# A change to a kernel

A Trainium2 kernel in raw Bass. Each change is traced through the code before it is run; then its result is given, and at the end why.

## The inputs

From the reference program:

~~~python
D_MODEL = 1024
BATCH = 1
SEQ = 256
DEPTH = 2
N_HEADS = 16
N_KV_GROUPS = 2
HEADS_PER_GROUP = N_HEADS // N_KV_GROUPS
HEAD_DIM = 64
N_KV_PARTS = 6
N_BRANCH = 3
L_CMP = 32
STRIDE_CMP = 16
L_SLC = 64
N_SEL = 16
WINDOW = 512
Q_CHUNK = 64
CONV_WIDTH = 31
FFN_HIDDEN = -(-(8 * D_MODEL) // (3 * 256)) * 256
EPS = 1e-6
NEG = -1e30
FORCE = 1e9
DEPTH_2 = 1
N_MEM = 256
D_MIX = D_MODEL
ML_HEADS = 4
ML_DH = D_MIX // 2 // ML_HEADS
ML_W = ML_HEADS * ML_DH
ML_CHUNK = 64
CONV_W = 4
FX_HEADS = 8
FX_DH = (D_MIX - ML_W) // FX_HEADS
FX_W = FX_HEADS * FX_DH
Q_BLOCK = 128
X_HEADS = 4
X_DH = D_MODEL // X_HEADS
D_FF = 4 * D_MODEL
IN_SIZES = (2 * ML_W, ML_W, ML_W, ML_HEADS, ML_HEADS, FX_W, FX_W, FX_W, FX_HEADS)
IN_COLS = 4 * ML_W + 2 * ML_HEADS + 3 * FX_W + FX_HEADS
_drawn_inputs = setup_inputs
def setup_inputs(seed=0):
    out = dict(first_inputs(seed))
    for name, value in second_inputs(seed + 1).items():
        if name != "x":
            out[name + "_2"] = value
    return out
def setup_inputs(seed=0):
    import zlib
    import numpy as np
    out = dict(_drawn_inputs(seed))
    spreads = {}
    factors = {'a_ln_b': 3.12,
     'cmp_pos_k': 8.0,
     'b_norm': 4.921,
     'ml_conv_b_2': 8.0,
     'ml_b_i_2': 64.0,
     'ml_b_f_2': 34.936,
     'fx_b_f_2': 26.168,
     'ln_x_2': 5.077,
     'ln_mem_2': 3.583}
    for name, (base, spread) in spreads.items():
        noise = np.random.default_rng([zlib.crc32(name.encode()), seed]).standard_normal(out[name].shape)
        drawn = base * np.exp(spread * noise) if base else spread * noise
        out[name] = __import__('jax').numpy.asarray(drawn.astype(out[name].dtype))
    for name, factor in factors.items():
        out[name] = (out[name] * factor).astype(out[name].dtype)
    return out
~~~

## The kernel

This version passes the check below. Parts that the changes do not touch are left out, as marked.

~~~python
from contextlib import ExitStack
import concourse.bass as bass
from concourse import mybir
F32 = mybir.dt.float32
F32R = mybir.dt.float32r
ACT = mybir.ActivationFunctionType
ALU = mybir.AluOpType
AX = mybir.AxisListType
P = 128
S, D = 256, 1024
TT = S // P
KT = D // P
EPS = 1e-6
NEG = -1e30
TAPS, TAPS2 = 31, 4
# ... lines 16 to 18 left out
HEADS, GROUPS, DH = 16, 2, 64
NCMP = 15
MLH, MLD = 4, 128
FXH = 8
XH = 4
# ... lines 24 to 30 stand in the diff
VECS = [("a_norm", 8), ("a_pw1_b", 16), ("a_dw_b", 8), ("a_ln_g", 8), ("a_ln_b", 8),
        ("kv_norm", 8), ("b_norm", 8), ("ffn_norm", 16), ("final_norm", 8), ("ln1_2", 8),
        ("ml_conv_b_2", 8), ("ln_x_2", 8), ("ln_mem_2", 8), ("ln2_2", 8)]
CONV, FFN0, NSA, FFN1, MID, IN2, MEM, CROSS, FF, LAST = range(10)
def build_kernel(nc, a, out):
    col, n = {}, 0
    for name, rows in VECS:
        col[name] = n
# ... lines 39 to 41 left out
    with ctx:
        def sb(name, shape, dt=F32):
            return ctx.enter_context(nc.sbuf_tensor(name, shape, dt))
        def halves(name, shape):
            return sb(name + "_hi", shape, F32R), sb(name + "_lo", shape, F32R)
        def sem(name):
            return ctx.enter_context(nc.semaphore(name))
        raw = [sb(f"raw{i}", [P, SLOT]) for i in range(RAWS)]
# ... lines 50 to 52 left out
        xn = halves("xn", [P, KT, S])
        ffa = halves("ffa", [P, 4, S])
        act = sb("act", [P, 7184])
        actf = act[:, :]
        PAD = TAPS - 1
# ... lines 58 to 64 left out
        ident = sb("ident", [P, P])
        ones = sb("ones", [P, P])
        mean_w = sb("mean_w", [P, P])
        vecT = sb("vecT", [P, P])
        tapT = sb("tapT", [P, KT, TAPS + TAPS2])
# ... lines 70 to 80 left out
        ptf = pt[:, :, :].rearrange("p a b -> p (a b)")
# ... lines 82 to 98 left out
        bank = [ctx.enter_context(nc.psum_tensor(f"bank{i}", [P, 512], F32)) for i in range(8)]
        def weights_of(i):
            return pt[:, i % 4, :] if i % 4 < 2 else scaled[:, i % 4 - 2, :]
        def scores_of(i):
            return soft[:, i % 4, :] if i % 4 < 3 else gain_row[:, 0:800]
        vecs = ptf[:, 0:P]
# ... lines 105 to 115 stand in the diff
        k2 = vf[:, 0:1024].rearrange("p (g b k) -> p g b k", g=GROUPS, b=2)
        vtok = vf[:, 1024:1536].rearrange("p (t b c) -> p t b c", t=TT, b=2)
        memk = actf[:, 0:2048].rearrange("p (f m) -> p f m", m=S)
        memv = actf[:, 2048:4096].rearrange("p (t c) -> p t c", t=TT)
        MLV = MLD + 1
        mlv = actf[:, 4096:4096 + TT * MLH * MLV].rearrange("p (t h c) -> p t h c", t=TT, c=MLV)
        mlo = actf[:, 5136:6160].rearrange("p (t c) -> p t c", t=TT)
        fxv = actf[:, 6160:7184].rearrange("p (t c) -> p t c", t=TT)
        row = scaled[0:FXH, :, :].rearrange("p a b -> p (a b)").rearrange("p (r t) -> p r t", t=S)
        memraw = actf[:, 0:2048].rearrange("p (t n) -> p t n", t=TT)
# ... lines 126 to 128 left out
        NSA_PIECES = [slice(256, 271), slice(0, 128), slice(128, 256),
                      slice(272, 287), slice(288, 544), slice(544, 800)]
        raw_loaded = [sem(f"raw_loaded{i}") for i in range(RAWS)]
# ... lines 132 to 139 left out
        small_loaded = sem("small_loaded")
        mem_loaded = sem("mem_loaded")
        gains_loaded = sem("gains_loaded")
        last_gain_loaded = sem("last_gain_loaded")
        xn_hi = sem("xn_hi")
# ... lines 145 to 150 stand in the diff
        o_hi = sem("o_hi")
        gates_copied = sem("gates_copied")
        out_stored = sem("out_stored")
        pool_step = sem("pool_step")
        consts_built = sem("consts_built")
# ... lines 156 to 162 left out
        xn_ready = sem("xn_ready")
        acc_done = sem("acc_done")
        out_ready = sem("out_ready")
        pre_turned = sem("pre_turned")
        pre_copied = sem("pre_copied")
# ... lines 168 to 175 stand in the diff
        squared = sem("squared")
        squares_summed = sem("squares_summed")
        halved = sem("halved")
        std_ready = sem("std_ready")
        normed = sem("normed")
# ... lines 181 to 307 left out
        def splitter(emit):
            at = [0]
# ... lines 310 to 329 left out
        def h_count(k, t):
            return TT * h_order.index(k) + t + 1
# ... lines 332 to 335 left out
        def tok(t):
            return slice(P * t, P * t + P)
        block = ctx.enter_context(nc.Block())
        vec_loads, tap_loads = [], []
        for name, rows in VECS:
            s = a[name]
            vec_loads.append((vecs[col[name]:col[name] + rows, :],
                              s.rearrange("(k p) -> k p", p=P) if len(s.shape) == 1 else
                              s.rearrange("a (k p) -> (a k) p", p=P)))
        tap_loads.append((taps[0:TAPS, :], a["a_dw_w"][0]))
        tap_loads.append((taps[TAPS:TAPS + TAPS2, :], a["ml_conv_w_2"][0]))
        for b, name in enumerate(("cmp_pos_k", "cmp_pos_v")):
            for g in range(2):
                tap_loads.append((pos[:, P * b + DH * g:P * b + DH * g + DH], a[name]))
        pool_loads, act_loads, sp_loads = vec_loads[0:3], vec_loads[3:9], vec_loads[9:]
        @block.sync
        def _(sp):
# ... lines 353 to 358 stand in the diff
                    if is_split[last]:
# ... lines 360 to 365 stand in the diff
                    for dst, src in sp_loads:
                        sp.dma_start(dst, src).then_inc(vecs_loaded_sp, 16)
                    for dst, src in tap_loads:
                        sp.dma_start(dst, src).then_inc(taps_loaded, 16)
            for t in range(TT):
                sp.wait_ge(out_ready, t + 1)
                sp.dma_start(out[0].rearrange("(t p) n -> p t n", p=P)[:, t, :],
                             scaled[:, t, :]).then_inc(out_stored, 16)
            sp.wait_ge(out_stored, 32)
        @block.gpsimd
        def _(pool):
            nc.gpsimd.memset(ident[:, :], 0.0).then_inc(pool_step, 1)
# ... lines 378 to 380 left out
            nc.gpsimd.affine_select(out=ident[:, :], in_=ident[:, :], compare_op=ALU.not_equal, fill=1.0,
                                    base=0, pattern=[[-1, P]], channel_multiplier=1).then_inc(consts_built, 1)
            for dst, src in pool_loads:
                pool.dma_start(dst, src).then_inc(vecs_loaded_pool, 16)
            def root(k):
                for t in range(TT):
                    c = TT * k + t
                    pool.wait_ge(ss_ready, c + 1)
                    nc.gpsimd.tensor_scalar(msq[:, c:c + 1], ssq[:, c:c + 1], EPS, None,
                                            ALU.add).then_inc(ms_ready, 1)
# ... lines 391 to 406 left out
            def mask(m, pattern, base, step):
                nc.gpsimd.affine_select(out=m, in_=m, compare_op=ALU.is_ge, fill=NEG, base=base,
                                        pattern=pattern, channel_multiplier=step).then_inc(consts_built, 1)
# ... lines 410 to 420 left out
            for i in range(HEADS):
                slope = 2.0 ** (-8.0 * (i + 1) / HEADS)
                nc.gpsimd.tensor_scalar(biases[:, i, 0:3 * P], dist8[:, :], slope, None, ALU.mult)
                nc.gpsimd.tensor_scalar(biases[:, i, 3 * P:3 * P + 32],
                                        dist8c[:, :, :].rearrange("p a b -> p (a b)"), slope, None,
                                        ALU.mult).then_inc(bias_built, 1)
            pool.wait_ge(h_ready, h_count(NSA, 0))
            nc.gpsimd.memset(ptf[:, 0:2 * 32 * 2 * NCMP], 0.0).then_inc(window_zero, 1)
# ... lines 429 to 431 left out
            nc.gpsimd.tensor_scalar(den[:, 4, :], den[:, 3, :], 1.0 / MLD, EPS, ALU.mult,
                                    ALU.add).then_inc(ml_ms, 1)
# ... lines 434 to 438 left out
        def _(sc):
            for dst, src in act_loads:
                sc.dma_start(dst, src).then_inc(vecs_loaded, 16)
            def split(c, m):
                sc.wait_ge(raw_loaded[c % RAWS], loads_through(c))
# ... lines 444 to 446 left out
                nc.scalar.activation(split_slot[m % SPLITS][0][:, 0:n], raw[c % RAWS][:, 0:n],
                                     ACT.Copy).then_inc(split_hi, 1)
            through = splitter(split)
            def squares(k, src, ready, together=False):
                idx = turning.index(k) if k in turning else None
                def diagonal(t):
# ... lines 453 to 455 left out
                    nc.scalar.activation(root_diag[:, t, :], ident[:, :], ACT.Copy,
                                         scale=rstd[:, TT * k + t:TT * k + t + 1]).then_inc(root_diag_ready, 1)
                for t in range(TT):
                    ready(t)
                    nc.scalar.activation(scaled[:, t, :], src[:, t, :], ACT.Square, scale=D ** -0.5,
# ... lines 461 to 469 left out
            def take_hi(k, which=0):
                name, off = gains[k][which]
                for n in range(4):
                    if which == 0:
                        sc.wait_ge(turned, 4 * turning.index(k) + n + 1)
                    for kt in (2 * n, 2 * n + 1):
                        g = col[name] + off + kt
                        x = nc.scalar.activation(xn[0][:, kt, :], bank[n][:, S * (kt % 2):S * (kt % 2) + S], ACT.Copy,
                                                 scale=vecT[:, g:g + 1])
                    x.then_inc(xn_hi, 1)
                if k in stage_before and which == 0:
                    through(last_before(k) + 3)
            sc.wait_ge(consts_built, 1)
            squares(CONV, h, lambda t: sc.wait_ge(x_loaded[t], 16), together=True)
# ... lines 484 to 497 stand in the diff
                if ft >= 4:
                    sc.wait_ge(glu_done, ft - 3)
# ... lines 500 to 509 stand in the diff
            sc.dma_start(pw2_row, a["a_pw2_b"]).then_inc(small_loaded, 16)
            sc.wait_ge(pads_zero, 1)
# ... lines 512 to 528 stand in the diff
                                     ACT.Square).then_inc(squared, 1)
            sc.wait_ge(stat_done, 2)
            nc.scalar.activation(softf[:, 0:S], bank[1][:, 0:S], ACT.Sqrt, bias=eps_col[:, :]).then_inc(std_ready, 1)
            for ft in range(KT):
                sc.wait_ge(normed, ft // 2 + 1)
                nc.scalar.activation(v[:, ft, :], v[:, ft, :], ACT.Silu,
                                     bias=vecT[:, col["a_ln_b"] + ft:col["a_ln_b"] + ft + 1],
                                     scale=vecT[:, col["a_ln_g"] + ft:col["a_ln_g"] + ft + 1]
                                     ).then_inc(silu_ready, 1)
            def ffn_act(which):
                stage = f"ffn{which}"
                for ft in range(FT):
                    through(chunk_of[stage + "_in"][ft] + 2)
                    n, b = UP0[stage] + ft, slice(S * (ft % 4), S * (ft % 4) + S)
                    sc.wait_ge(up_done, n + 1)
                    nc.scalar.activation(softf[:, b], bank[ft % 4][:, 0:S], ACT.Silu).then_inc(gate_act, 1)
                    sc.wait_ge(glu_done, n + 1)
                    if ft >= 4:
                        sc.wait_ge(*freed[chunk_of[stage + "_out"][ft // 2 - 2]])
                    nc.scalar.activation(ffa[0][:, ft % 4, :], ptf[:, b], ACT.Copy).then_inc(ffa_hi, 1)
# ... lines 549 to 553 left out
            def nsa_exp(i):
                s = scores_of(i)
                sc.wait_ge(shifted, i + 1)
                for n, piece in enumerate(NSA_PIECES):
                    x = nc.scalar.activation(s[:, piece], s[:, piece], ACT.Exp, scale=-1.0,
                                             bias=nmax[:, i % 2, n:n + 1], accum_out=rsum[:, i % 2, n:n + 1])
# ... lines 560 to 563 left out
            for half in range(2):
                nc.scalar.activation(k2[DH * half:DH * half + DH, 1, :, :].rearrange("p b k -> p (b k)"),
                                     bank[5][DH:P, :], ACT.Copy).then_inc(kv_act, 1)
# ... lines 567 to 573 left out
            for b in range(4):
# ... lines 575 to 578 left out
                nc.scalar.activation(qTf[:, 512 * b:512 * b + 512], bank[Q_BANK[b]][:, :],
                                     ACT.Copy).then_inc(q_ready, 1)
                if b == 0:
# ... lines 582 to 584 left out
                    nc.scalar.activation(vcmp[:, :], bank[7][0:NCMP, P:2 * P], ACT.Copy).then_inc(kv_act, 1)
            def nsa_evac(i):
# ... lines 587 to 591 left out
                nc.scalar.activation(dst[0:NCMP, 768 + P:1024], bank[5][0:NCMP, 384:512],
                                     ACT.Copy).then_inc(pt_act, 1)
            def out_hi(pv, dst, src):
                sc.wait_ge(pv_done, pv)
                nc.scalar.activation(dst, src, ACT.Copy).then_inc(o_hi, 1)
# ... lines 597 to 609 left out
            sc.dma_start(gain_row[:, :], a["final_norm"].rearrange("(a n) -> a n", a=1)
                         .broadcast_to([P, D])).then_inc(gains_loaded, 16)
# ... lines 612 to 616 left out
            sc.dma_start(gain_row[:, :], a["ln_f_2"].rearrange("(a n) -> a n", a=1)
                         .broadcast_to([P, D])).then_inc(last_gain_loaded, 16)
# ... lines 619 to 621 left out
            for b in range(4):
                through(chunk_of["ml_qk"][b] + 2)
                sc.wait_ge(in2_done, b + 1)
                nc.scalar.activation(u[:, 2 * b:2 * b + 2, PAD:PAD + S],
                                     bank[b][:, :].rearrange("p (f t) -> p f t", f=2),
                                     ACT.Copy).then_inc(in2_act, 1)
# ... lines 628 to 635 left out
            for b in range(4):
                through(chunk_of["fx_q"][0] + b + 2)
                sc.wait_ge(in2_done, 7 + b)
                nc.scalar.activation(qTf[:, 512 * b:512 * b + 512], bank[b][:, :], ACT.Copy).then_inc(in2_act, 1)
# ... lines 640 to 646 left out
            def memory_evac(b):
# ... lines 648 to 650 left out
                nc.scalar.activation(dst, bank[XKV_BANK[b]][:, :], ACT.Copy).then_inc(xkv_act, 1)
# ... lines 652 to 657 left out
            def mlstm_exp(i):
# ... lines 659 to 661 left out
                nc.scalar.activation(w[:, S:3 * P], w[:, S:3 * P], ACT.Exp,
                                     bias=rcol[:, 1, i:i + 1]).then_inc(ml_exp, 1)
# ... lines 664 to 672 left out
            def fx_exp(i):
# ... lines 674 to 677 left out
                nc.scalar.activation(s[:, P:3 * P], s[:, P:3 * P], ACT.Exp, scale=-1.0,
                                     bias=nmax[:, i % 2, 1:2],
                                     accum_out=rsum[:, i % 2, 1:2]).then_inc(exp_done, 1)
            def fx_evac(i):
# ... lines 682 to 687 left out
                nc.scalar.activation(pt[:, i % 2, 0:3 * P], bank[6 + i % 2][:, 0:3 * P],
                                     ACT.Copy).then_inc(pt_act, 1)
# ... lines 690 to 701 left out
            for t in range(TT):
                sc.wait_ge(ml_turned, t + 1)
                nc.scalar.activation(xn[0][:, 0:MLH, tok(t)], bank[4 + t][:, :].rearrange("p (h c) -> p h c", h=MLH),
                                     ACT.Copy).then_inc(o_hi, 1)
# ... lines 706 to 715 left out
            for b in range(4):
# ... lines 717 to 721 left out
                nc.scalar.activation(qTf[:, 512 * b:512 * b + 512], bank[b][:, :], ACT.Copy).then_inc(q_ready, 1)
            def x_evac(i):
# ... lines 724 to 727 left out
                nc.scalar.activation(pt[:, i % 2, 0:512], bank[6 + i % 2][:, :], ACT.Copy).then_inc(pt_act, 1)
# ... lines 729 to 739 left out
            for g in range(D_FF // S):
# ... lines 741 to 745 left out
                sc.wait_ge(glu_done, n + 1)
                if g >= 2:
                    sc.wait_ge(*freed[chunk_of["ff_out"][g - 2]])
                nc.scalar.activation(ffa[0][:, 2 * (g % 2):2 * (g % 2) + 2, :].rearrange("p f t -> p (f t)"),
                                     ptf[:, 512 * (g % 4):512 * (g % 4) + 512], ACT.Copy).then_inc(ffa_hi, 1)
            h_squares(LAST)
        @block.vector
        def _(ve):
            links = [0]
            def link(x):
                links[0] += 1
                x.then_inc(dve_link, 1)
                ve.wait_ge(dve_link, links[0])
            def less_hi(dst, src, hi):
                return nc.vector.tensor_tensor(dst, src, hi.bitcast(F32), ALU.subtract)
            def split(c, m):
                ve.wait_ge(split_hi, m + 1)
                n, (hi, lo) = used_cols[c], split_slot[m % SPLITS]
                less_hi(lo[:, 0:n], raw[c % RAWS][:, 0:n], hi[:, 0:n]).then_inc(split_lo, 1)
            through = splitter(split)
            def take(k, which=0):
                name, off = gains[k][which]
                for n in range(4):
                    ve.wait_ge(xn_hi, xn_before[k] + 4 * which + n + 1)
                    for kt in (2 * n, 2 * n + 1):
                        g = col[name] + off + kt
                        x = nc.vector.scalar_tensor_tensor(
                            out=xn[1][:, kt, :], in0=bank[n][:, S * (kt % 2):S * (kt % 2) + S],
                            scalar=vecT[:, g:g + 1], in1=xn[0][:, kt, :].bitcast(F32),
                            op0=ALU.mult, op1=ALU.subtract)
                    x.then_inc(xn_ready, 1)
            def add(k):
                last = last_before(k)
                through(last + 1)
                for n, (t, c) in enumerate(ends(k)):
                    if t and c == (0 if k in (NSA, MID, LAST) else 1):
                        through(last + 2)
                    ve.wait_ge(acc_done, 4 * residuals.index(k) + n + 1)
                    part = h[:, t, 512 * c:512 * c + 512]
                    x = nc.vector.tensor_tensor(part, part, bank[4 + 2 * t + c][:, :], ALU.add)
                    if c == 1:
# ... lines 787 to 792 stand in the diff
            through(0)
            take(CONV)
            def glu_pw1(ft):
                through(chunk_of["pw1"][ft] + 2)
                ve.wait_ge(gate_act, ft + 1)
                b = col["a_pw1_b"] + ft
                nc.vector.scalar_tensor_tensor(
                    out=u[:, ft, PAD:PAD + S], in0=bank[ft % 4][:, 0:S], scalar=vecT[:, b:b + 1],
                    in1=softf[:, S * (ft % 4):S * (ft % 4) + S], op0=ALU.add, op1=ALU.mult).then_inc(glu_done, 1)
            glu_pw1(0)
            ve.wait_ge(pre_turned, 2)
            nc.vector.tensor_copy(tapT[:, :, :].rearrange("p k c -> p (k c)"),
                                  bank[5][:, 0:KT * (TAPS + TAPS2)]).then_inc(pre_copied, 1)
            ve.wait_ge(pre_turned, 3)
# ... lines 807 to 842 stand in the diff
            for j in range(2):
                part = v[:, 4 * j:4 * j + 4, :]
                nc.vector.tensor_tensor(part, part, bank[0][:, 0:S].unsqueeze(1).broadcast_to([P, 4, S]),
                                        ALU.subtract).then_inc(centred, 1)
            for j in range(2):
                ve.wait_ge(squared, j + 1)
                x = nc.vector.tensor_tensor(actf[:, D * j:D * j + 512], actf[:, D * j:D * j + 512],
                                            actf[:, D * j + 512:D * j + D], ALU.add)
# ... lines 851 to 853 left out
            link(x)
            link(nc.vector.tensor_tensor(actf[:, 0:512], actf[:, 0:512], actf[:, D:D + 512], ALU.add))
            nc.vector.tensor_tensor(actf[:, 0:S], actf[:, 0:S], actf[:, S:2 * S], ALU.add).then_inc(squares_summed, 1)
            ve.wait_ge(std_ready, 1)
            link(nc.vector.reciprocal(softf[:, S:2 * S], softf[:, 0:S]))
            def normalise(g):
                part = v[:, 2 * g:2 * g + 2, :]
                nc.vector.tensor_tensor(part, part, softf[:, S:2 * S].unsqueeze(1).broadcast_to([P, 2, S]),
                                        ALU.mult).then_inc(normed, 1)
            def silu_halves(g):
                ve.wait_ge(silu_ready, 2 * g + 2)
                part = (slice(None), slice(2 * g, 2 * g + 2))
# ... lines 866 to 878 left out
            def glu(which):
                stage = f"ffn{which}"
                for ft in range(FT):
# ... lines 882 to 884 left out
                    nc.vector.tensor_tensor(ptf[:, b], bank[ft % 4][:, S:2 * S], softf[:, b],
                                            ALU.mult).then_inc(glu_done, 1)
                    ve.wait_ge(ffa_hi, FT * which + ft + 1)
                    less_hi(ffa[1][:, ft % 4, :], ptf[:, b], ffa[0][:, ft % 4, :]).then_inc(ffa_ready, 1)
# ... lines 889 to 893 left out
            for b in range(2):
                kv = bank[4][:, S * b:S * b + S].rearrange("p (n l) -> p l n", l=16)
                for part in range(2):
                    ls = slice(16 * part, 16 * part + 16)
                    for g in range(GROUPS):
                        half = slice(DH * g, DH * g + DH)
                        nc.vector.tensor_tensor(window[half, b, ls, g, :], kv[half, :, part:part + NCMP],
                                                posT[half, b, ls].unsqueeze(2).broadcast_to([DH, 16, NCMP]),
                                                ALU.add).then_inc(window_ready, 1)
# ... lines 903 to 917 left out
            def nsa_shift(i):
# ... lines 919 to 922 left out
                for n, piece in enumerate(NSA_PIECES):
                    t, branch = n // 3, n % 3
                    if branch == 0:
                        src, bias = bank[i % 2][:, piece], biases[:, i, 3 * P + 16 * t:3 * P + 16 * t + NCMP]
                    elif t == 0:
                        src, bias = bank[i % 2][:, piece], biases[:, i, 0:P]
                    else:
                        src, bias = bank[2 + i % 2][:, S * (branch - 1):S * branch], biases[:, i, P:3 * P]
                    x = nc.vector.tensor_tensor_reduce(out=scores_of(i)[:, piece], in0=src, in1=bias,
                                                       scale=-DH ** -0.5, scalar=3e38, op0=ALU.add, op1=ALU.min,
# ... lines 933 to 937 left out
            def nsa_coef(i):
                ve.wait_ge(inverse_ready, i + 1)
                nc.vector.tensor_tensor(coef[:, i % 2, :].rearrange("p (t n) -> p t n", t=TT),
                                        rcol[:, 0, 0:6].rearrange("p (t n) -> p t n", t=TT),
                                        gate_of[:, :, :, i], ALU.mult).then_inc(coef_ready, 1)
# ... lines 943 to 983 left out
            for t in range(TT):
                ve.wait_ge(rstd_ready, TT * MID + t + 1)
                nc.vector.scalar_tensor_tensor(out=h[:, t, :], in0=h[:, t, :],
                                               scalar=rstd[:, TT * MID + t:TT * MID + t + 1], in1=gain_row[:, :],
                                               op0=ALU.mult, op1=ALU.mult).then_inc(h_ready, 1)
# ... lines 989 to 991 left out
            for group in range(2):
                through(chunk_of["ml_qk"][2 * group + 1] + 2)
                ve.wait_ge(in2_act, 2 * group + 2)
                for j in range(TAPS2):
                    for f in range(4):
                        ft = 4 * group + f
                        src = u[:, ft, PAD - TAPS2 + 1 + j:PAD - TAPS2 + 1 + j + S]
                        tap = tapT[:, ft, TAPS + j:TAPS + j + 1]
# ... lines 1000 to 1033 left out
            nc.vector.scalar_tensor_tensor(out=row[:, 2:4, :], in0=row[:, 0:2, :], scalar=-1.0, in1=row[:, 0:2, :],
                                           op0=ALU.mult, op1=ALU.min).then_inc(rows_done, 1)
            through(chunk_of["xkv_k"][3])
            ve.wait_ge(act_link, 1)
            nc.vector.tensor_scalar(row[:, 4:6, :], row[:, 2:4, :], 1.0, None, ALU.add).then_inc(rows_done, 1)
# ... lines 1039 to 1053 left out
            nc.vector.scalar_tensor_tensor(out=row[:, 2, :], in0=row[:, 5, :], scalar=-1.0, in1=row[:, 6, :],
                                           op0=ALU.mult, op1=ALU.subtract).then_inc(rows_done, 1)
# ... lines 1056 to 1059 left out
            def ml_shifted(i):
# ... lines 1061 to 1064 left out
                nc.vector.tensor_tensor(w[:, S:3 * P], m[:, P:S], causalT[:, S:3 * P], ALU.add).then_inc(ml_shift, 1)
            def ml_weighed(i):
# ... lines 1067 to 1069 left out
                nc.vector.scalar_tensor_tensor(out=pt[:, i % 2, 0:3 * P], in0=bank[2 * (i % 2)][:, 0:3 * P],
                                               scalar=MLD ** -0.5, in1=soft[:, i % 2, 0:3 * P],
                                               op0=ALU.mult, op1=ALU.mult).then_inc(ml_weight, 1)
# ... lines 1073 to 1099 left out
            def fx_shift(i):
# ... lines 1101 to 1105 left out
                nc.vector.tensor_tensor_reduce(out=s[:, 0:P], in0=b[:, 0:P], in1=causal[:, 0:P],
                                               scale=-DH ** -0.5, scalar=3e38, op0=ALU.add, op1=ALU.min,
                                               accum_out=nmax[:, i % 2, 0:1])
                nc.vector.tensor_tensor_reduce(out=s[:, P:3 * P], in0=b[:, P:3 * P], in1=causal[:, P:3 * P],
                                               scale=-DH ** -0.5, scalar=3e38, op0=ALU.add, op1=ALU.min,
# ... lines 1111 to 1125 left out
            for i in range(FXH):
# ... lines 1127 to 1132 left out
                if i == 1:
                    ve.wait_ge(act_link, 4)
                    nc.vector.tensor_reduce(den[:, 3, :], mlsq, AX.X, ALU.add).then_inc(ml_sq, 1)
                if i == 4:
# ... lines 1137 to 1139 left out
                    for t in range(TT):
                        nc.vector.tensor_tensor(numv[:, t, :, 0:MLD], numv[:, t, :, 0:MLD],
                                                mlo[:, t, :].rearrange("p (h c) -> p h c", h=MLH),
                                                ALU.mult).then_inc(ml_out, 1)
# ... lines 1144 to 1150 left out
            def x_shift(i):
# ... lines 1152 to 1154 left out
                nc.vector.tensor_scalar(nmax[:, i % 2, 2:4], nmax[:, i % 2, 0:2], XSCALE, None,
                                        ALU.mult).then_inc(shifted, 1)
# ... lines 1157 to 1174 left out
            for g in range(D_FF // S):
# ... lines 1176 to 1178 left out
                nc.vector.scalar_tensor_tensor(out=ptf[:, b], in0=bank[g % 4][:, :], scalar=0.0,
                                               in1=softf[:, 512 * (g % 3):512 * (g % 3) + 512],
                                               op0=ALU.max, op1=ALU.mult).then_inc(glu_done, 1)
# ... lines 1182 to 1187 left out
            for t in range(TT):
                ve.wait_ge(rstd_ready, TT * LAST + t + 1)
                nc.vector.scalar_tensor_tensor(out=scaled[:, t, :], in0=h[:, t, :],
                                               scalar=rstd[:, TT * LAST + t:TT * LAST + t + 1], in1=gain_row[:, :],
                                               op0=ALU.mult, op1=ALU.mult).then_inc(out_ready, 1)
        @block.tensor
        def _(te):
            mm = nc.tensor.matmul
            turn_of = [0]
            def weights(stage, n, k, unsplit=False):
# ... lines 1198 to 1200 left out
                if not is_split[c]:
                    te.wait_ge(raw_loaded[c % RAWS], loads_through(c))
# ... lines 1203 to 1205 left out
            def used(c, x):
# ... lines 1207 to 1272 left out
            def down(stage, g, count, ready):
                c, w = weights(stage, g, 2)
                te.wait_ge(ffa_ready, ready)
                for t in range(TT):
                    for half in range(2):
                        for q in range(2):
                            kt = 2 * g + q
                            x = mm3(bank[4 + 2 * t + half][:, :], part(ffa, ALL, kt % 4, tok(t)),
                                    part(w, ALL, q, slice(512 * half, 512 * half + 512)),
# ... lines 1282 to 1284 left out
                if 2 * g + 2 < count:
                    used(c, x)
# ... lines 1287 to 1290 left out
            nc.tensor.transpose(bank[4][:, 0:P], vecs, ident[:, :]).then_inc(pre_turned, 1)
            turn(CONV)
            def turn_taps():
                te.wait_ge(taps_loaded, 16 * len(tap_loads))
                m = TAPS + TAPS2
                for k in range(KT):
                    x = nc.tensor.transpose(bank[5][:, m * k:m * k + m], taps[:, P * k:P * k + P], ident[0:m, 0:m])
                x.then_inc(pre_turned, 1)
# ... lines 1299 to 1329 stand in the diff
            mm(bank[1][:, 0:S], mean_w[:, :], actf[:, 0:S], start=True, stop=True).then_inc(stat_done, 1)
            te.wait_ge(small_loaded, 16 * 6)
            residual_product("pw2", bias=True, ready=lambda kt: (silu_lo, kt // 2 + 1))
            def ffn(k, which):
                stage = f"ffn{which}"
                turn(k)
                for g in range(FC + 1):
                    if g < FC:
                        for ft in (2 * g, 2 * g + 1):
                            feature_pair(stage + "_in", ft, ft % 4,
                                         (glu_done, UP0[stage] + ft - 3) if ft >= 4 else None,
# ... lines 1341 to 1347 left out
            c, w = weights("kv", 2, KT)
            for t in range(TT):
                x = tokens(bank[6][:, S * t:S * t + S], w, ALL, t)
            used(c, x)
# ... lines 1352 to 1410 left out
            def nsa_pv(p):
# ... lines 1412 to 1425 left out
                for e in range(2):
                    mm(dst[e], vcmp[:, d], w[e][0:NCMP, 768:1024], start=False, stop=True).then_inc(pv_done, 1)
# ... lines 1428 to 1470 left out
            def mlstm_score(i):
# ... lines 1472 to 1476 left out
                mm(s[:, S:3 * P], v[:, 4 + i, P:S], v[:, i, P:S], start=True, stop=True).then_inc(ml_score, 1)
            def mlstm_pv(i):
# ... lines 1479 to 1484 left out
                mm(dst[:, MLV:2 * MLV], p[:, S:3 * P], mlv[:, 1, i, :], start=False, stop=True).then_inc(ml_num, 1)
            te.wait_ge(xkv_act, 3)
            te.wait_ge(qk_ready, KT)
# ... lines 1488 to 1535 left out
            def fx_pv(i):
# ... lines 1537 to 1543 left out
                mm(dst[:, P:S], fxv[:, 1, d], pt[:, i % 2, S:3 * P], start=False, stop=True).then_inc(pv_done, 1)
# ... lines 1545 to 1587 left out
            def x_pv(i):
                te.wait_ge(pt_act, HEADS + FXH + i + 1)
                for half in range(2):
                    at = S * i + P * half
# ... lines 1592 to 1629 left out
~~~

## The check

Each version is built for the chip and then run in the instruction-level simulator with its race detector on. The run must end, and the outputs must be finite and agree with the reference within bounds. A version can fail by a data race, a semaphore race, a deadlock, NaN or inf, wrong values, a read of memory that it has not written, or a refusal by the build. The simulator fills memory that was never written with NaN and refuses most reads of bytes that still belong to an earlier tile.

## Change 1, to the kernel above

~~~diff
--- before.py
+++ after.py
@@ -24,7 +24,6 @@
 D_FF = 4 * D
 RAWS, SPLITS = 4, 3
 SLOT = 2048
-TAPG = 8
 XSCALE = (D // XH) ** -0.5
 Q_BANK = [0, 1, 4, 5]
 XKV_BANK = [0, 1, 2, 6, 4, 5, 4, 5]
@@ -105,11 +104,16 @@
         taps = vf[0:TAPS + TAPS2, 0:D]
         pos = ptf[0:32, 256:512]
         pw2_row = qT[0:1, 0:4, :].rearrange("p a b -> p (a b)")
-        CONV_DVE, SHARED, SHARED_TAPS = 4, 4, 28
-        pe_taps = {ft: list(range(SHARED_TAPS if ft == SHARED else 0, TAPS)) for ft in range(CONV_DVE, KT)}
-        groups = [(ft, js[i:i + TAPG]) for ft, js in pe_taps.items() for i in range(0, len(js), TAPG)]
-        NDIAG = 7
-        diag = actf[:, 0:NDIAG * TAPG * P].rearrange("p (g t c) -> p g t c", t=TAPG, c=P)
+        QUAD, NQ = 32, P // 32
+        ROUNDS, SPAN = 8, S + 28
+        CONV_DVE = [0, 1, 2]
+        CONV_PE = [3, 4, 5, 6, 7]
+        RING = 3
+        quad_u = actf[:, 0:RING * NQ * SPAN].rearrange("p (r a x) -> p r a x", a=NQ, x=SPAN)
+        at = RING * NQ * SPAN
+        quad_w = actf[:, at:at + RING * NQ * ROUNDS * QUAD].rearrange("p (r a j c) -> p r a j c", a=NQ, j=ROUNDS, c=QUAD)
+        quad_taps = ptf[:, 512:512 + NQ * KT * ROUNDS].rearrange("p (a f j) -> p a f j", a=NQ, f=KT)
+        quad_one = ptf[:, 768:768 + QUAD]
         window = ptf[:, 0:2 * 32 * 2 * NCMP].rearrange("p (b l g n) -> p b l g n", b=2, l=32, g=GROUPS)
         BIAS = 416
         biases = actf[:, 0:HEADS * BIAS].rearrange("p (h c) -> p h c", c=BIAS)
@@ -145,6 +149,11 @@
         ffa_hi = sem("ffa_hi")
         ffa_ready = sem("ffa_ready")
         conv_link = sem("conv_link")
+        quad_set = sem("quad_set")
+        quad_taps_turned = sem("quad_taps_turned")
+        quad_built = sem("quad_built")
+        quad_loaded = [sem(f"quad_loaded{i}") for i in range(RING)]
+        quad_done = sem("quad_done")
         conv_dve = sem("conv_dve")
         silu_hi = sem("silu_hi")
         silu_lo = sem("silu_lo")
@@ -168,8 +177,6 @@
         up_done = sem("up_done")
         gate_act = sem("gate_act")
         glu_done = sem("glu_done")
-        diag_built = sem("diag_built")
-        diag_used = sem("diag_used")
         conv_out = sem("conv_out")
         stat_done = sem("stat_done")
         centred = sem("centred")
@@ -353,6 +360,19 @@
             for t in range(TT):
                 sp.dma_start(h[:, t, :], a["x"][0].rearrange("(t p) n -> p t n", p=P)[:, t, :]
                              ).then_inc(x_loaded[t], 16)
+            def shift_copies(n):
+                ft, slot = CONV_PE[n], n % RING
+                sp.wait_ge(glu_done, ft + 1)
+                if n == 0:
+                    sp.wait_ge(quad_set, RING)
+                if n >= RING:
+                    sp.wait_ge(quad_done, n - RING + 1)
+                for g in range(NQ):
+                    w = SPAN - (g == NQ - 1)
+                    for q in range(NQ):
+                        sp.dma_start(quad_u[QUAD * g:QUAD * g + QUAD, slot, q, 0:w],
+                                     u[QUAD * q:QUAD * q + QUAD, ft, g:g + w]).then_inc(quad_loaded[slot], 16)
+            conv_at = {ft + RAWS + 1: n for n, ft in enumerate(CONV_PE)}
             for c, parts in enumerate(chunks):
                 if c >= RAWS:
                     last = c - RAWS
@@ -360,6 +380,8 @@
                         sp.wait_ge(*lo_count(last))
                     else:
                         sp.wait_ge(*freed[last])
+                if c in conv_at:
+                    shift_copies(conv_at[c])
                 for place, src in parts:
                     sp.dma_start(place(raw[c % RAWS]), src).then_inc(raw_loaded[c % RAWS], 16)
                 if c == 0:
@@ -484,14 +506,6 @@
             through(0)
             sc.wait_ge(pre_copied, 1)
             take_hi(CONV)
-            def diagonals(g):
-                ft, js = groups[g]
-                if g >= NDIAG:
-                    sc.wait_ge(diag_used, g - NDIAG + 1)
-                for q, j in enumerate(js):
-                    x = nc.scalar.activation(diag[:, g % NDIAG, q, :], ident[:, :], ACT.Copy,
-                                             scale=tapT[:, ft, j:j + 1])
-                x.then_inc(diag_built, 1)
             for ft in range(KT):
                 through(chunk_of["pw1"][ft] + 2)
                 sc.wait_ge(up_done, ft + 1)
@@ -500,10 +514,6 @@
                 nc.scalar.activation(softf[:, S * (ft % 4):S * (ft % 4) + S], bank[ft % 4][:, S:2 * S], ACT.Sigmoid,
                                      bias=vecT[:, col["a_pw1_b"] + 8 + ft:col["a_pw1_b"] + 9 + ft]
                                      ).then_inc(gate_act, 1)
-                if ft == 0:
-                    sc.wait_ge(pre_copied, 3)
-                if ft < NDIAG:
-                    diagonals(ft)
             through(chunk_of["pw2"][2])
             for b, name in enumerate(("phi_k_w2", "phi_v_w2")):
                 sc.dma_start(phi2[:, b, :], a[name]).then_inc(small_loaded, 16)
@@ -512,17 +522,11 @@
             for b, (name, m) in enumerate((("fx_b_f_2", FXH), ("ml_b_f_2", MLH), ("ml_b_i_2", MLH))):
                 sc.dma_start(gate_bias[0:m, b:b + 1], a[name].rearrange("a n -> n a")).then_inc(small_loaded, 16)
             sc.dma_start(gain_ml[:, :], a["ml_norm_2"].broadcast_to([P, MLH * MLD])).then_inc(gains_loaded, 16)
-            built = NDIAG
-            for ft in range(CONV_DVE, KT):
-                used = max(g for g in range(len(groups)) if groups[g][0] == ft) + 1
-                while built < min(used + NDIAG, len(groups)):
-                    diagonals(built)
-                    built += 1
-                if ft != SHARED:
-                    sc.wait_ge(diag_used, used)
-                    nc.scalar.activation(v[:, ft, :], bank[ft][:, 0:S], ACT.Identity,
-                                         bias=vecT[:, col["a_dw_b"] + ft:col["a_dw_b"] + ft + 1]
-                                         ).then_inc(conv_out, 1)
+            for n, ft in enumerate(CONV_PE):
+                sc.wait_ge(quad_done, n + 1)
+                nc.scalar.activation(v[:, ft, :], bank[4 + n % 4][:, 0:S], ACT.Identity,
+                                     bias=vecT[:, col["a_dw_b"] + ft:col["a_dw_b"] + ft + 1]
+                                     ).then_inc(conv_out, 1)
             for j in range(2):
                 sc.wait_ge(centred, j + 1)
                 nc.scalar.activation(actf[:, D * j:D * j + D], vf[:, D * j:D * j + D],
@@ -787,6 +791,8 @@
                         x.then_inc(h_ready, 1)
             nc.vector.memset(gate_bias[:, :], 0.0).then_inc(pads_zero, 1)
             nc.vector.memset(u[:, :, 0:PAD], 0.0).then_inc(pads_zero, 1)
+            for r in range(RING):
+                nc.vector.memset(quad_u[P - QUAD:P, r, :, SPAN - 1:SPAN], 0.0).then_inc(quad_set, 1)
             ve.wait_ge(pre_turned, 1)
             nc.vector.tensor_copy(vecT[:, :], bank[4][:, 0:P]).then_inc(pre_copied, 1)
             ve.wait_ge(pre_copied, 1)
@@ -807,36 +813,49 @@
             nc.vector.tensor_copy(posT[:, :, :].rearrange("p b l -> p (b l)"), bank[6][:, 0:64]).then_inc(pre_copied, 1)
             glu_pw1(1)
             ve.wait_ge(pre_copied, 3)
-            tasks = [lambda ft=ft: glu_pw1(ft) for ft in range(2, KT)]
+            for g in range(NQ):
+                q = slice(QUAD * g, QUAD * g + QUAD)
+                x = nc.vector.tensor_copy(quad_one[q, :], ident[q, q])
+            link(x)
+            ve.wait_ge(quad_taps_turned, 1)
+            link(nc.vector.tensor_copy(quad_taps[:, :, :, :].rearrange("p a f j -> p (a f j)"),
+                                       bank[7][:, 0:NQ * KT * ROUNDS]))
+            link(nc.vector.memset(quad_taps[P - QUAD:P, :, :, ROUNDS - 1:ROUNDS], 0.0))
+            def quad_weights(n):
+                if n >= RING:
+                    ve.wait_ge(quad_done, n - RING + 1)
+                shape = [P, NQ, ROUNDS, QUAD]
+                nc.vector.tensor_tensor(quad_w[:, n % RING, :, :, :],
+                                        quad_taps[:, :, CONV_PE[n], :].unsqueeze(3).broadcast_to(shape),
+                                        quad_one[:, :].unsqueeze(1).unsqueeze(1).broadcast_to(shape),
+                                        ALU.mult).then_inc(quad_built, 1)
+            tasks = []
+            for ft in range(2, KT):
+                tasks.append(lambda ft=ft: glu_pw1(ft))
+                if ft - 2 < len(CONV_PE):
+                    tasks.append(lambda n=ft - 2: quad_weights(n))
             tasks += [lambda j=j: through(chunk_of["pw2"][j]) for j in range(3)]
             ve.wait_ge(glu_done, 2)
             taps_done, tap_done = 0, {}
-            for fts in ((0, 1), (2, 3, SHARED)):
-                for j in range(TAPS):
-                    if j % 4 == 3 and tasks:
-                        tasks.pop(0)()
-                    if SHARED in fts and j == SHARED_TAPS:
-                        fts = fts[:-1]
-                    for f, ft in enumerate(fts):
-                        tap, dst, src = tapT[:, ft, j:j + 1], v[:, ft, :], u[:, ft, j:j + S]
-                        b = col["a_dw_b"] + ft
-                        if j == 0:
-                            ve.wait_ge(glu_done, ft + 1)
-                            x = nc.vector.tensor_scalar(dst, src, tap, vecT[:, b:b + 1], ALU.mult, ALU.add)
-                        else:
-                            ve.wait_ge(conv_link, tap_done[ft])
-                            x = nc.vector.scalar_tensor_tensor(out=dst, in0=src, scalar=tap, in1=dst,
-                                                               op0=ALU.mult, op1=ALU.add)
-                        if j == TAPS - 1:
-                            x.then_inc(conv_dve, 1)
-                        else:
-                            taps_done += 1
-                            tap_done[ft] = taps_done
-                            x.then_inc(conv_link, 1)
-            ve.wait_ge(diag_used, 1 + max(g for g in range(len(groups)) if groups[g][0] == SHARED))
-            ve.wait_ge(conv_link, tap_done[SHARED])
-            nc.vector.tensor_tensor(v[:, SHARED, :], v[:, SHARED, :], bank[SHARED][:, 0:S],
-                                    ALU.add).then_inc(conv_dve, 1)
+            for j in range(TAPS):
+                if j % 2 == 1 and tasks:
+                    tasks.pop(0)()
+                for ft in CONV_DVE:
+                    tap, dst, src = tapT[:, ft, j:j + 1], v[:, ft, :], u[:, ft, j:j + S]
+                    b = col["a_dw_b"] + ft
+                    if j == 0:
+                        ve.wait_ge(glu_done, ft + 1)
+                        x = nc.vector.tensor_scalar(dst, src, tap, vecT[:, b:b + 1], ALU.mult, ALU.add)
+                    else:
+                        ve.wait_ge(conv_link, tap_done[ft])
+                        x = nc.vector.scalar_tensor_tensor(out=dst, in0=src, scalar=tap, in1=dst,
+                                                           op0=ALU.mult, op1=ALU.add)
+                    if j == TAPS - 1:
+                        x.then_inc(conv_dve, 1)
+                    else:
+                        taps_done += 1
+                        tap_done[ft] = taps_done
+                        x.then_inc(conv_link, 1)
             for task in tasks:
                 task()
             ve.wait_ge(stat_done, 1)
@@ -1299,31 +1318,49 @@
                 for b in range(2):
                     x = nc.tensor.transpose(bank[6][:, 32 * b:32 * b + 32], pos[:, P * b:P * b + P], ident[0:32, 0:32])
                 x.then_inc(pre_turned, 1)
+            def turn_quads():
+                te.wait_ge(pre_copied, 2)
+                for q in range(NQ):
+                    for g in range(NQ):
+                        x = mm(bank[7][QUAD * g:QUAD * g + QUAD, KT * ROUNDS * q:KT * ROUNDS * q + KT * ROUNDS],
+                               ident[:, QUAD * q:QUAD * q + QUAD], tapT[:, :, g:g + 4 * ROUNDS:4],
+                               start=True, stop=True)
+                x.then_inc(quad_taps_turned, 1)
+            def conv(n):
+                slot = n % RING
+                te.wait_ge(quad_built, n + 1)
+                te.wait_ge(quad_loaded[slot], 16 * NQ * NQ * (n // RING + 1))
+                if n >= 4:
+                    te.wait_ge(conv_out, n - 3)
+                for j in range(ROUNDS):
+                    for q in range(NQ):
+                        x = mm(bank[4 + n % 4][QUAD * q:QUAD * q + QUAD, 0:S], quad_w[:, slot, q, j, :],
+                               quad_u[:, slot, q, 4 * j:4 * j + S], start=j == 0, stop=j == ROUNDS - 1)
+                x.then_inc(quad_done, 1)
             for ft in range(KT):
                 feature_pair("pw1", ft, ft % 4, (glu_done, ft - 3) if ft >= 4 else None,
                              xn_before[CONV] if ft == 0 else None)
                 if ft == 0:
                     turn_taps()
+                if ft == 1:
+                    turn_quads()
+                if ft == KT - 2:
+                    conv(0)
+            for n in range(1, len(CONV_PE)):
+                conv(n)
             def mean(ft, dst, src, stage):
                 x = mm(dst, mean_w[:, :], src, start=ft == 0, stop=ft == KT - 1)
                 if ft == KT - 1:
                     x.then_inc(stat_done, 1)
             te.wait_ge(pads_zero, 2)
             te.wait_ge(consts_built, 9)
-            for g, (ft, js) in enumerate(groups):
-                te.wait_ge(glu_done, ft + 1)
-                te.wait_ge(diag_built, g + 1)
-                for q, j in enumerate(js):
-                    x = mm(bank[ft][:, 0:S], diag[:, g % NDIAG, q, :], u[:, ft, j:j + S],
-                           start=j == pe_taps[ft][0], stop=j == TAPS - 1)
-                x.then_inc(diag_used, 1)
             te.wait_ge(glu_done, KT)
-            order = list(range(SHARED + 1, KT)) + list(range(SHARED + 1))
+            order = sorted(range(KT), key=lambda ft: (CONV_PE + CONV_DVE).index(ft))
             for n, ft in enumerate(order):
-                if ft > SHARED:
-                    te.wait_ge(conv_out, ft - SHARED)
+                if ft in CONV_PE:
+                    te.wait_ge(conv_out, CONV_PE.index(ft) + 1)
                 else:
-                    te.wait_ge(conv_dve, ft + 1)
+                    te.wait_ge(conv_dve, CONV_DVE.index(ft) + 1)
                 x = mm(bank[0][:, 0:S], mean_w[:, :], v[:, ft, :], start=n == 0, stop=n == KT - 1)
             x.then_inc(stat_done, 1)
             te.wait_ge(squares_summed, 1)
~~~

### Trace

1. The hunks, in diff order.
 - Constants: TAPG goes.
 - Views: the diagonal views go. CONV_DVE becomes the list [0, 1, 2], and CONV_PE = [3..7]. `quad_u` and `quad_w` sit in actf, `quad_taps` and `quad_one` in ptf 512:800.
 - Semaphores: `quad_set`, `quad_taps_turned`, `quad_built`, `quad_loaded[3]` and `quad_done` are added; `diag_built` and `diag_used` go.
 - SP: `shift_copies(n)` runs before chunks 8..12.
 - ACT: `diagonals` goes. The conv evacuation reads bank 4+n%4 after `quad_done`.
 - DVE: three pad memsets, the tap and identity setup, `quad_weights`, a new task list, and one tap loop over features 0, 1, 2.
 - PE: `turn_quads` into bank 7, `conv(n)` into banks 4..7, and a new order for the mean product.

2. Space and shapes. `quad_u` takes 3·4·284 = 3408 columns and `quad_w` 3·4·8·32 = 3072, together 6480 of actf's 7184. `quad_taps` is 4·8·8 = 256 columns (512:768) and `quad_one` is 768:800. Those miss `vecs` (0:128) and `pos` (256:512). ptf is read up to column 2048 later, so they fit.

3. Arithmetic of the quads. The tap slice `g:g+4*ROUNDS:4` at g=3 names 3, 7, ..., 31, inside the 35 columns. Index 31 belongs to the second filter, and `memset(quad_taps[P - QUAD:P, :, :, ROUNDS - 1:ROUNDS], 0.0)` removes it. The copy at g=3 has w=283 and reads u columns 3:286, exactly PAD+S. Column 283 of partitions 96..127 comes from the `quad_set` memsets, which SP awaits at n=0. The last product reads 28:284, which is written.

4. PSUM. In `turn_quads`, g picks the output quadrant and q the columns 64q:64q+64. Each start clears written bits, not data, and nothing accumulates there. In `conv`, each q has its own quadrant of the bank, and start at j=0 clears only bank × quadrant, as the Trainium skill's PSUM page gives it. The four interleaved groups are therefore independent. Output starts 0/32/64/96 are the legal column tiles. conv(3) reuses bank 7 after `quad_built` 4, later than the DVE copy of bank 7. conv(4) reuses bank 4 after `conv_out` 1.

5. Ring reuse. Slot 0 is filled by n=0 and n=3. The fill n=3 waits `quad_done` 1, and PE waits for 16·16 = 256 and then 512. `quad_weights(3)` also waits `quad_done` 1. Both writers are gated, and only full totals are awaited.

6. Could SP starve the split pipeline? The chunk numbering lines are left out; with pw1 as chunks 0..7, copies(0) before chunk 8 wait `glu_done` 4. Feature 3 needs `through` 5, and chunks up to 7 are loaded. copies(4) before chunk 12 wait `glu_done` 8, where `through` 9 is needed and 11 is loaded. That closes. `quad_weights(3)` stands before glu_pw1(6) and needs conv(0), which follows feature_pair 6. That pair needs only split 6 and `glu_done` 3, both earlier, so this part holds no cycle.

7. The DVE stream itself. The issue order is glu_pw1(0), the tapT copy, the posT copy, glu_pw1(1), then `quad_one`, the wait for `quad_taps_turned` 1, the two quad_taps writes, and `ve.wait_ge(glu_done, 2)`. PE reaches `turn_quads` after feature_pair 1, which needs no later glu, so that wait is met. At this point `glu_done` can reach 2. The features from 2 on exist only as closures in `tasks`, whose first entry is `lambda: glu_pw1(2)`.

8. The tap loop, first trips.
 - j=0: `if j % 2 == 1 and tasks` is false, so no task is issued.
 - ft=0: `ve.wait_ge(glu_done, 1)`, met.
 - ft=1: `ve.wait_ge(glu_done, 2)`, met.
 - ft=2: `ve.wait_ge(glu_done, 3)`.
 Who raises `glu_done` to 3? The increment sits on the `scalar_tensor_tensor` in glu_pw1, a DVE instruction, and the third is that of glu_pw1(2). It is popped first at j=1, which stands behind this wait in the same queue.

9. Is there another source for the third increment? The other printed increments are in the ffn glu and the ff loop. Both are DVE code after this loop. ACT, PE and SP only wait on `glu_done`. Every earlier glu_pw1 call is printed, and there are two. The removed version ran `(0, 1)` first and popped seven tasks there (j = 3, 7, ..., 27), so glu_pw1(2) was issued before the second group's j=0. Merging feature 2 into the first group takes that away.

10. The spread of the stall. DVE stays at `glu_done` 3. ACT runs on to ft=6 at the latest, where `sc.wait_ge(up_done, 7)` would block, unless missing splits stop it sooner. PE stops for lack of `split_lo`, or at feature_pair 6. SP stops at copies(0) on `glu_done` 4. No engine can raise the count, on any schedule.

11. Remaining places. `conv_dve` rises for 0, 1, 2 in order at j=30, matching the waits index+1. The mean order is 3..7, 0, 1, 2 with matching counts. The 14 tasks would fit the 15 odd values of j. None of this is reached.

12. Weighing. Space, shapes, quadrants and ring reuse close on printed lines. The self-wait of DVE on `glu_done` 3 at j=0, ft=2 is certain and comes before any output. The forecast is a deadlock in which the Vector queue waits for an increment that stands behind it in its own program.

Verdict before the run: it deadlocks (chance of passing: 2 in 100).

### Result

The version deadlocked.

~~~text
DeadlockException: Deadlock detected!
simulate(): machine quiescent with 21 timeline(s) still parked — deadlock:
  core 0 I-2144: parked on SemWait { wait: SyncWait { sync_type: semaphore, id: 150, ant_name: Some("glu_done"), wait_mode: sem_ge_imm, wait_value: Some(3), wait_reg: None }, receive_overhead_ns: 7 }
  core 0 I-4024: parked on SemWait { wait: SyncWait { sync_type: semaphore, id: 105, ant_name: Some("split_lo"), wait_mode: sem_ge_imm, wait_value: Some(5), wait_reg: None }, receive_overhead_ns: 12 }
  core 0 I-581: parked on SemWait { wait: SyncWait { sync_type: semaphore, id: 138, ant_name: Some("ss_ready"), wait_mode: sem_ge_imm, wait_value: Some(3), wait_reg: None }, receive_overhead_ns: 35 }
[cut]
~~~

## Trying a fix

Step 8 found it: I-2144, parked on `glu_done` 3, is the Vector wait at j=0, ft=2. `split_lo` 5 and `ss_ready` 3 are likely followers. The repair must issue glu_pw1(2) before the merged tap loop; popping the first task does so and keeps the three-feature group.

~~~diff
--- before.py
+++ after.py
@@ -837,4 +837,5 @@
             tasks += [lambda j=j: through(chunk_of["pw2"][j]) for j in range(3)]
             ve.wait_ge(glu_done, 2)
+            tasks.pop(0)()
             taps_done, tap_done = 0, {}
             for j in range(TAPS):
~~~

The pop issues glu_pw1(2), whose product needs only earlier features, so `glu_done` reaches 3 before the loop waits for it. Thirteen tasks remain for 15 odd values of j. `quad_weights(3)` needs conv(0), hence copies after glu_pw1(3); `quad_weights(4)` needs conv(1), hence glu_pw1(4). Both precede their waits. The risk is a second fault behind the stall: left-out users of `actf` or `ptf`, or left-out waits on old counts. Chance of passing: 77 in 100.

The patched version passed the check.

The run confirms that issuing glu_pw1(2) ahead of the merged loop ends the stall. It was not run on a chip. The patch cures the fault and keeps the whole change; it gives up the taps of features 0 and 1 that could precede feature 2's gate. The try's `must` was too strict: glu_pw1(2) has to be issued before the wait at j=0, ft=2, not before the loop, so popping at even j, which was not run, would mend the same place. The message names no engine; reading I-2144 as the Vector wait is an inference.

## Why change 1 failed

The code decides this: a queue cannot pass its own wait. The Trainium skill's TensorE page calls VectorE's queue strict FIFO, and its page on hangs lists unsatisfiable semaphore waits as a cause, so a chip would hang too (not run). Before the change, the group `(0, 1)` needed only gates already issued, and its trips at j = 3, 7, ..., 27 issued the rest.

The trace in hindsight. The verdict before the run was right. Step 8 decided it by running j = 0 for features 0, 1, 2; step 9 closed off any other source of the increment.

Step 10 is false where it says "SP stops at copies(0) on `glu_done` 4". Before chunk 8, `last = c - RAWS` is 4, and the wait for chunk 4's release stands ahead of `if c in conv_at`. With low halves stuck at 4, SP stops there, likely on `split_lo` 5.

The parked `split_lo` 5 also bears on that step's open choice for PE: likely stopped at the fifth feature pair, so ACT does not get to ft = 6. Steps 6 and 10 rested on left-out chunk numbering, and the try on the left-out bodies of `splitter` and `feature_pair`. The patched version's pass supports the closures on ring, banks and quadrants within the simulator.

To carry over. When loop groups are merged while the producers sit in a task list popped by the same engine's loop, run the trips by hand in issue order, beginning with the first, and check that each semaphore wait whose increment comes from the same engine has that increment already issued on that queue. A wait on another engine's increment is safe from this fault only if that increment does not itself need work that stands behind the wait.
